# A change to a kernel

A Trainium2 kernel in Tile. Each change is traced through the code before it is run; then its result is given, and at the end why.

## The inputs

From the reference program:

~~~python
D_MODEL = 1024
BATCH = 1
SEQ = 2048
DEPTH = 1
EPS = 1e-6
HG_HEADS = 8
HG_DK = 128
HG_DV = 128
HG_KW = HG_HEADS * HG_DK
HG_WIDTH = HG_HEADS * HG_DV
HG_CHUNK = 64
M2_HEADDIM = 64
M2_WIDTH = D_MODEL
M2_HEADS = M2_WIDTH // M2_HEADDIM
M2_GROUPS = 2
M2_STATE = 128
M2_CONV = 4
M2_CHUNK = 128
M2_CONV_DIM = M2_WIDTH + 2 * M2_GROUPS * M2_STATE
MIX_WIDTH = HG_WIDTH + M2_WIDTH
IN_COLS = 2 * HG_KW + 2 * HG_WIDTH + M2_WIDTH + M2_CONV_DIM + M2_HEADS
kernel_name = "hymba_style_hgrn2_mamba2_hybrid"
_first_inputs = setup_inputs
_narrow_inputs = setup_inputs
~~~

The reference program's inputs, by name, type and shape:

~~~text
x: float32 [1, 2048, 1024]
norm_w: float32 [1, 1024]
w_in: float32 [1, 1024, 6672]
hg_lb_logits: float32 [2, 1024]
hg_norm_w: float32 [1, 1024]
m2_conv_w: float32 [1, 4, 1536]
m2_conv_b: float32 [1, 1536]
m2_dt_bias: float32 [1, 16]
m2_a_log: float32 [1, 16]
m2_d_skip: float32 [1, 16]
m2_norm_w: float32 [1, 1024]
w_out: float32 [1, 2048, 1024]
final_norm_w: float32 [1024]
~~~

## The kernel

This version passes the check below. Parts that the changes do not touch are left out, as marked.

~~~python
from contextlib import ExitStack
import concourse.bass as bass
import concourse.tile as tile
from concourse import mybir
from concourse._compat import with_exitstack
F32 = mybir.dt.float32
F32R = mybir.dt.float32r
I32 = mybir.dt.int32
AF = mybir.ActivationFunctionType
ALU = mybir.AluOpType
AX = mybir.AxisListType
PSUM = bass.MemoryType.PSUM
DRAM = bass.MemoryType.DRAM
P = 128
D = 1024
KT = D // P
S = 2048
TB = 512
NTB = S // TB
WIN = 128
NW = TB // WIN
# ... lines 22 to 24 left out
NCT = 52
PRE = 3
@with_exitstack
def hybrid_layer(ctx, tc, xT, wt, wdt, wout, small, rows, out):
    nc = tc.nc
    V, A, G, T = nc.vector, nc.scalar, nc.gpsimd, nc.tensor
    cp = ctx.enter_context(tc.tile_pool(name="cp", bufs=1))
    wp = ctx.enter_context(tc.tile_pool(name="wp", bufs=2))
    dp = ctx.enter_context(tc.tile_pool(name="dp", bufs=1, space=DRAM))
    pj = ctx.enter_context(tc.tile_pool(name="pj", bufs=2, space=PSUM))
    px = ctx.enter_context(tc.tile_pool(name="px", bufs=6, space=PSUM))
    def bank(name):
        return px.tile([P, TB], F32, tag="mx", name=name)
    ident = cp.tile([P, P], F32, name="ident")
    ones = cp.tile([P, P], F32, name="ones")
    triu = cp.tile([P, P], F32, name="triu")
    G.memset(ones, 1.0)
    G.affine_select(out=ident, in_=ones, pattern=[[-1, P]], compare_op=ALU.is_equal,
                    fill=0.0, base=0, channel_multiplier=1)
# ... lines 44 to 50 stand in the diff
    m2n = sm[:, 32:40]
    cw = sm[:, 40:88].rearrange("p (c j) -> p c j", j=4)
# ... lines 53 to 64 stand in the diff
    wpos = {}
    wtiles = {}
    state = {"next": 0, "att": 0}
    def w_emit(i):
        c = worder[i]
        raw = wp.tile([P, KT, P], F32, tag="raw", bufs=3, name=f"wr{i}")
        state["wdma"] = nc.sync.dma_start(raw, wt[c])
        hi = wp.tile([P, KT, P], F32R, tag="wh", bufs=5, name=f"wh{i}")
        lo = wp.tile([P, KT, P], F32R, tag="wl", bufs=5, name=f"wl{i}")
        A.copy(hi, raw)
        V.tensor_sub(lo, raw, hi.bitcast(F32))
        wtiles[i] = (hi, lo)
    def w_get(i):
        while state["next"] < min(len(worder), i + PRE):
            w_emit(state["next"])
            state["next"] += 1
        return wtiles[i]
# ... lines 82 to 91 stand in the diff
        for w in range(NW):
            V.tensor_scalar(dg[:, w, :], ident, r[:, w:w + 1], None, ALU.mult)
        T.matmul(ps, lhsT=ones, rhs=dg.rearrange("p w t -> p (w t)"), start=True, stop=True)
    lb = cp.tile([P, HG], F32, name="lb")
    oml = cp.tile([P, HG], F32, name="oml")
    lmx = cp.tile([P, HG], F32, name="lmx")
    le = cp.tile([P, HG, 2], F32, name="le")
    V.tensor_tensor(lmx, lbl[:, :, 0], lbl[:, :, 1], op=ALU.max)
    for r in range(2):
        V.tensor_tensor(le[:, :, r], lbl[:, :, r], lmx, op=ALU.subtract)
    A.activation(le, le, AF.Exp)
    V.tensor_tensor(lmx, le[:, :, 0], le[:, :, 1], op=ALU.add)
    V.reciprocal(lmx, lmx)
    V.tensor_tensor(lb, le[:, :, 0], lmx, op=ALU.mult)
    V.tensor_scalar(oml, lb, -1.0, 1.0, ALU.mult, ALU.add)
    negA = cp.tile([P, M2H], F32, name="negA")
    A.activation(negA, rw[:, 16:32], AF.Exp)
    V.tensor_scalar(negA, negA, -1.0, None, ALU.mult)
    md32 = cp.tile([P, 32], F32, name="md32")
# ... lines 111 to 115 left out
    for b in (2, 8):
        nb = 32 // b
        bm = cp.tile([P, nb], F32, name=f"bm{b}")
        V.tensor_reduce(bm, md32.rearrange("p (k r) -> p k r", r=b), axis=AX.X, op=ALU.add)
        bm4 = bm.rearrange("p (g j) -> p g j", j=4)
        m = cp.tile([P, nb // 4, 6, b], F32, name=f"mask{b}")
        for slot, blk in enumerate((0, 1, 2, 1, 0, 0)):
            V.tensor_copy(m[:, :, slot, :], bm4[:, :, blk].unsqueeze(2).broadcast_to([P, nb // 4, b]))
        masks[b] = m.bitcast(I32)
    atts = []
    for i in range(2):
        att = cp.tile([P, NW, P], F32, name=f"att{i}")
        V.memset(att, 0.0)
        atts.append(att)
    hgS = cp.tile([P, HG, P], F32, name="hgS")
    m2S = cp.tile([P, 8, P], F32, name="m2S")
    V.memset(hgS, 0.0)
    V.memset(m2S, 0.0)
    hist = cp.tile([P, 12, 3], F32, name="hist")
    V.memset(hist, 0.0)
    rstg = cp.tile([P, NTB, 2, NW], F32, name="rstg")
    V.memset(rstg, 1.0)
# ... lines 138 to 144 stand in the diff
    V.tensor_add(sel, md32[0:32, 0:16], md32[0:32, 16:32])
    mix_d = [[dp.tile([P, TB], F32, name=f"mixd{e}_{t}") for t in range(NTB)] for e in range(16)]
    rg_d = [dp.tile([32, P], F32, name=f"rgd{t}") for t in range(2)]
    cs_d = [dp.tile([NW * M2H, P], F32, name=f"csd{t}") for t in range(NTB)]
    mid = ExitStack()
    hp = mid.enter_context(tc.tile_pool(name="hp", bufs=2))
    mp = mid.enter_context(tc.tile_pool(name="mp", bufs=2))
    KB2 = 512
    SLOTS = {"t1": (KB2, 2), "t2": (KB2, 2), "t3": (768, 2), "t4": (KB2, 2), "t5": (KB2, 1), "t6": (KB2, 1),
             "t7": (KB2, 1), "t8": (KB2, 1), "t9": (KB2, 3), "ta": (KB2, 2), "mb2": (896, 1), "mb8": (896, 1)}
    def slot(tag, shape, name):
        n, bufs = SLOTS[tag]
        t = mp.tile([P, n], F32, tag=tag, bufs=bufs, name=name)
        m = 1
        for z in shape:
            m *= z
        t = t[:, 0:m]
        if len(shape) == 1:
            return t
# ... lines 164 to 210 stand in the diff
        return ps
    def transpose4(dst_ps, src):
        for w in range(NW):
            T.transpose(dst_ps[:, w * P:(w + 1) * P], src[:, w * P:(w + 1) * P], ident)
    n64 = NW * M2H
    def dt_unit(tb, r):
        def p0():
            hh, hl = hts[tb]
            ps = pj.tile([P, TB], F32, tag="pj", name=f"dt{tb}")
            for n in range(2 * KT):
                T.matmul(ps[0:32, :], lhsT=wd[:, n % KT, :], rhs=(hh, hl)[n // KT][:, n % KT, :],
                         start=(n == 0), stop=(n == 2 * KT - 1))
            r["dT"] = slot("t3", [TB], f"dT{tb}")
            A.copy(r["dT"][0:32, :], ps[0:32, :])
        def st(nm, bufs=1):
            return mp.tile([P, NW, M2H], F32, tag=nm, bufs=bufs, name=f"{nm}{tb}")
        def m0():
            dT = r["dT"]
            pn = bank(f"dtn{tb}")
            for w in range(NW):
                T.matmul(pn[:, w * 16:(w + 1) * 16], lhsT=dT[0:32, w * P:(w + 1) * P], rhs=sel,
                         start=True, stop=True)
            bc = lambda a: a.unsqueeze(1).broadcast_to([P, NW, M2H])
            xd, u, s_, s2, pl = st("xd"), st("du"), st("ds"), st("ds2"), st("dpl")
            dt = st("dt", 2)
            V.tensor_tensor(xd, pn[:, :n64].rearrange("p (w h) -> p w h", h=M2H), bc(dtb), op=ALU.add)
# ... lines 237 to 239 left out
            V.tensor_scalar(s_, u, 2.0, None, ALU.add)
# ... lines 241 to 243 left out
            V.tensor_scalar(pl, s2, 2.0 / 17, 2.0 / 15, ALU.mult, ALU.add)
            for c in (13, 11, 9, 7, 5, 3, 1):
                V.tensor_tensor(pl, pl, s2, op=ALU.mult)
                V.tensor_scalar(pl, pl, 2.0 / c, None, ALU.add)
            V.tensor_tensor(pl, pl, s_, op=ALU.mult)
            V.scalar_tensor_tensor(dt, xd, 0.0, pl, op0=ALU.max, op1=ALU.add)
            a = st("xd")
            V.tensor_tensor(a, dt, bc(negA), op=ALU.mult)
            r["dt"], r["a"] = dt, a
        def m1():
            dt = r["dt"]
            pc = bank(f"cs{tb}")
            af = r["a"].rearrange("p w h -> p (w h)")
            T.matmul(pc[:, 0:n64], lhsT=triu, rhs=af, start=True, stop=True)
            T.matmul(pc[:, n64:2 * n64], lhsT=ones, rhs=af, start=True, stop=True)
            cs, ecl, dec = st("cs", 2), st("ecl", 2), st("dec", 2)
            pcv = pc[:, 0:2 * n64].rearrange("p (z w h) -> p z w h", z=2, h=M2H)
            V.tensor_copy(cs, pcv[:, 0])
            V.tensor_tensor(dec, pcv[:, 1], cs, op=ALU.subtract)
            A.activation(ecl, pcv[:, 1], AF.Exp)
            A.activation(dec, dec, AF.Exp)
            V.tensor_tensor(dec, dec, dt, op=ALU.mult)
            pt = bank(f"cst{tb}")
            T.transpose(pt[0:n64, 0:P], cs.rearrange("p w h -> p (w h)"), ident)
            cst = mp.tile([n64, P], F32, tag="cst", bufs=1, name=f"cst{tb}")
# ... lines 269 to 275 stand in the diff
        G.tensor_copy(u[:, 0:3], hist[:, c, :])
        G.tensor_copy(hist[:, c, :], u[:, TB:TB + 3])
        A.activation(dst, u[:, 3:], AF.Identity, bias=cb_[:, c:c + 1], scale=cw[:, c, 3:4])
        for j in (2, 1, 0):
            V.scalar_tensor_tensor(dst, u[:, j:j + TB], cw[:, c, j:j + 1], dst, op0=ALU.mult, op1=ALU.add)
        A.activation(u[:, 3:], dst, AF.Sigmoid)
        G.tensor_tensor(dst, dst, u[:, 3:], op=ALU.mult)
    def bc_unit(tb, g, ws, r):
        nm = f"{g}_{tb}"
        def p0():
            r["BT"] = slot("t5", [TB], f"BT{nm}")
            conv_silu(proj(hts[tb], w_get(ws[0]), f"pB{nm}"), 8 + g, f"B{nm}", r["BT"])
        def p1():
            r["CT"] = slot("t4", [TB], f"CT{nm}")
            conv_silu(proj(hts[tb], w_get(ws[1]), f"pC{nm}"), 10 + g, f"C{nm}", r["CT"])
        def m0():
            BT, CT = r["BT"], r["CT"]
            pB = bank(f"tB{nm}")
            transpose4(pB, BT)
            Bn = mp.tile([P, NW, P], F32, tag="Bn", bufs=2, name=f"Bn{nm}")
            A.copy(Bn.rearrange("p w n -> p (w n)"), pB)
            pc = bank(f"cb{nm}")
            for w in range(NW):
                sl = slice(w * P, (w + 1) * P)
                T.matmul(pc[:, sl], lhsT=BT[:, sl], rhs=CT[:, sl], start=True, stop=True)
            cbT = mp.tile([P, NW, P], F32, tag="cb", bufs=2, name=f"cbT{nm}")
# ... lines 302 to 308 stand in the diff
        csb = mp.tile([P, NW, 2, P], F32, tag="csb", bufs=2, name=f"csb{nm}")
        src = cs_d[tb].rearrange("(w h) t -> w h t", h=M2H)[:, h0:h0 + 2, :]
        nc.sync.dma_start(csb, src.partition_broadcast(P))
        ecs = mp.tile([P, NW, P], F32, tag="ecsT", bufs=2, name=f"ecs{nm}")
        for i in range(2):
            ps_ = slice(64 * i, 64 * i + 64)
            A.activation(ecs[ps_], csb[ps_, :, i, :], AF.Exp)
        for w in range(NW):
            for i in range(2):
                V.tensor_scalar(csb[:, w, i, :], csb[:, w, i, :], dts["cs"][:, w, h0 + i:h0 + i + 1],
                                0.0, ALU.subtract, ALU.min)
        csf = csb.rearrange("p w h t -> p (w h t)")
# ... lines 321 to 332 stand in the diff
        def p1():
            pz = proj(hts[tb], w_get(ws[1]), f"pz{nm}")
# ... lines 335 to 340 stand in the diff
            xn = slot("t6", [TB], f"xn{nm}")
            A.copy(xn, pxn)
            r["xdt"], xdc = slot("mb2", [TB], f"xdt{nm}"), slot("mb8", [TB], f"xdc{nm}")
            V.tensor_tensor(v4(xdc), v4(xn), sc(dts["dec"]), op=ALU.mult)
            V.tensor_tensor(v4(r["xdt"]), v4(xn), sc(dts["dt"]), op=ALU.mult)
# ... lines 346 to 352 stand in the diff
                T.matmul(pS[:, sl], lhsT=bc["Bn"][:, w, :], rhs=xdc[:, sl], start=True, stop=True)
            St = slot("t9", [NW, P], f"mS{nm}")
            prevs = [carry["S"]]
            for w in range(NW):
                dst = m2S[:, ct, :] if (w == NW - 1 and last) else St[:, w, :]
                for i in range(2):
                    sl = slice(i * 64, i * 64 + 64)
                    V.scalar_tensor_tensor(dst[:, sl], prevs[w][:, sl], dts["ecl"][:, w, h0 + i:h0 + i + 1],
                                           pS[:, w * P + i * 64:w * P + i * 64 + 64],
                                           op0=ALU.mult, op1=ALU.add)
                prevs.append(dst)
            carry["S"] = prevs[NW]
            r["prevs"] = prevs
            pd = bank(f"yd{nm}")
            for w in range(NW):
                for i in range(2):
                    T.matmul(pd[64 * i:64 * i + 64, w * P:(w + 1) * P],
                             lhsT=xdt[:, w * P + i * 64:w * P + i * 64 + 64], rhs=csb[:, w, i, :],
                             start=True, stop=True)
            r["y"] = y = slot("t8", [TB], f"y{nm}")
# ... lines 373 to 379 stand in the diff
                T.matmul(po[:, sl], lhsT=prevs[w], rhs=bc["CT"][:, sl], start=True, stop=True)
            t = ecs.rearrange("p w t -> p (w t)")
            V.tensor_tensor(t, po, t, op=ALU.mult)
            V.tensor_tensor(y, y, t, op=ALU.add)
            V.tensor_tensor(y, y, r["sz"], op=ALU.mult)
            nc.sync.dma_start(mix_d[8 + ct][tb], y)
            if c == 0:
                sq["acc"] = slot("ta", [TB], f"sqa{nm}")
                A.activation(sq["acc"], y, AF.Square)
# ... lines 389 to 400 stand in the diff
        by32 = lambda a: a.rearrange("p (w t) -> p w t", t=32)
        def pf():
            f, k = slot("t1", [TB], f"f{nm}"), slot("t2", [TB], f"k{nm}")
            ps = proj(hts[tb], w_get(ws[0]), f"pf{nm}")
            A.activation(f, ps, AF.Sigmoid)
            A.activation(k, ps, AF.Sigmoid, scale=-1.0)
            V.tensor_scalar(f, f, oml[:, hd:hd + 1], lb[:, hd:hd + 1], ALU.mult, ALU.add)
            V.tensor_scalar(k, k, oml[:, hd:hd + 1], None, ALU.mult)
            r["f"], r["k"] = f, k
        def pq():
            r["mvA"] = mvA = slot("t3", [NQ, 48], f"mvA{nm}")
            ps = proj(hts[tb], w_get(ws[1]), f"pq{nm}")
            mq = mvA[:, :, 0:32]
            A.activation(mq, by32(ps), AF.Sigmoid)
            V.tensor_tensor(mq, by32(ps), mq, op=ALU.mult)
        def pv():
            ps = proj(hts[tb], w_get(ws[2]), f"pv{nm}")
            r["vT"] = slot("t5", [TB], f"vT{nm}")
            A.copy(r["vT"], ps)
        def pg():
            ps = proj(hts[tb], w_get(ws[3]), f"pg{nm}")
            r["sg"] = sg = slot("t4", [TB], f"sg{nm}")
            A.activation(sg, ps, AF.Sigmoid)
            V.tensor_tensor(sg, ps, sg, op=ALU.mult)
        def quarters(ps, cols):
            k = r["k"]
            for w in range(NW):
                for j in range(4):
                    Q = 4 * w + j
                    T.matmul(ps[32 * j:32 * j + 32, 48 * w:48 * w + 48], lhsT=k[:, 32 * Q:32 * Q + 32],
                             rhs=cols(Q), start=True, stop=True)
        def m0():
# ... lines 433 to 439 left out
            psA = bank(f"A{nm}")
            quarters(psA, lambda Q: mvA[:, Q, :])
            r["MB2"] = MB2 = slot("mb2", [64, 7, 2], f"MB2_{nm}")
# ... lines 443 to 446 left out
            r["tot"] = tot = mp.tile([P, 256], F32, tag="tot2", bufs=1, name=f"tot2_{nm}")
# ... lines 448 to 450 left out
            r["atq"] = atq = mp.tile([P, NW, 32], F32, tag="atq", bufs=1, name=f"atq{nm}")
            V.tensor_tensor(k2[:, :, 0], k2[:, :, 0], f2[:, :, 1], op=ALU.mult)
            pA = psA[:, 0:192].rearrange("p (w c) -> p w c", w=NW)
            V.tensor_tensor(atq, pA[:, :, 0:32], md32.unsqueeze(1).broadcast_to([P, NW, 32]), op=ALU.mult)
            V.copy_predicated(atq.rearrange("p w (g r) -> p w g r", r=2)[:, :, :, 1],
                              maskPi.unsqueeze(1).broadcast_to([P, NW, 16]), pA[:, :, 32:48])
        def level(b):
# ... lines 458 to 462 left out
            tb_ = lambda j, n: tt[:, :, j].unsqueeze(2).broadcast_to([P, ng, n])
            V.tensor_tensor(mb[:, :, 4, :], mb[:, :, 3, :], tb_(2, b), op=ALU.mult)
            V.tensor_tensor(mb[:, :, 5:7, :], mb[:, :, 2:5:2, :],
                            tt[:, :, 1].unsqueeze(2).unsqueeze(3).broadcast_to([P, ng, 2, b]), op=ALU.mult)
            ps = bank(f"B{b}_{nm}")
            quarters(ps, lambda Q: mb[:, Q * gq:(Q + 1) * gq, 1:7, :].rearrange("p g s r -> p g (s r)"))
            if b == 2:
                r["MB8"] = MB8 = slot("mb8", [16, 7, 8], f"MB8_{nm}")
                nx = MB8[:, :, 0:4, :].rearrange("p g s (j r) -> p g s j r", r=2)
                src = mb.rearrange("p (g s) j r -> p g s j r", s=4)
                t0 = tot.rearrange("p (g s j) -> p g s j", s=4, j=4)[:, :, :, 0]
                A.copy(nx[:, :, :, 0, :], src[:, :, :, 0, :])
# ... lines 475 to 502 left out
        def m1():
            level(2)
        def m2():
# ... lines 506 to 508 left out
            for j in range(4):
                qs = slice(32 * j, 32 * j + 32)
                G.tensor_copy(att[qs, :, qs], r["atq"][qs])
            pvn = bank(f"vn{nm}")
            transpose4(pvn, r["vT"])
            r["v"] = slot("t6", [TB], f"v{nm}")
            A.copy(r["v"], pvn)
        def m3():
            tot, k, qa, att, v = r["tot"], r["k"], r["qa"], r["att"], r["v"]
            ph = bank(f"H{nm}")
            phw = ph[:, 0:384].rearrange("p (w c) -> p w c", w=NW)
            for w in range(NW):
                for i in range(2):
                    o = w * P + 64 * i
                    T.matmul(phw[64 * i:64 * i + 32, w, 0:32], lhsT=k[:, o:o + 32], rhs=qa[:, o + 32:o + 64],
                             start=True, stop=True)
            t32 = tot.rearrange("p (g j) -> p g j", j=2)
            q32 = qa.rearrange("p (g j r) -> p g j r", j=2, r=32)
            k32 = k.rearrange("p (g j r) -> p g j r", j=2, r=32)
            b32 = lambda j: t32[:, :, j].unsqueeze(2).broadcast_to([P, 8, 32])
            V.tensor_tensor(q32[:, :, 1, :], q32[:, :, 1, :], b32(0), op=ALU.mult)
            V.tensor_tensor(k32[:, :, 0, :], k32[:, :, 0, :], b32(1), op=ALU.mult)
            t64 = mp.tile([P, 8], F32, tag="tot64", bufs=1, name=f"tot64_{nm}")
            V.tensor_tensor(t64, t32[:, :, 0], t32[:, :, 1], op=ALU.mult)
            for w in range(NW):
                o = w * P
                T.matmul(phw[0:64, w, 32:96], lhsT=k[:, o:o + 64], rhs=qa[:, o + 64:o + 128], start=True, stop=True)
            t64v = t64.rearrange("p (g j) -> p g j", j=2)
            q64 = qa.rearrange("p (g j r) -> p g j r", j=2, r=64)
            k64 = k.rearrange("p (g j r) -> p g j r", j=2, r=64)
            b64 = lambda j: t64v[:, :, j].unsqueeze(2).broadcast_to([P, NW, 64])
            V.tensor_tensor(k64[:, :, 0, :], k64[:, :, 0, :], b64(1), op=ALU.mult)
            V.tensor_tensor(q64[:, :, 1, :], q64[:, :, 1, :], b64(0), op=ALU.mult)
            r["tw"] = tw = mp.tile([P, NW], F32, tag="totw", bufs=1, name=f"totw_{nm}")
            V.tensor_tensor(tw, t64v[:, :, 0], t64v[:, :, 1], op=ALU.mult)
            A.copy(att[0:32, :, 32:64], phw[0:32, :, 0:32])
            A.copy(att[64:96, :, 96:128], phw[64:96, :, 0:32])
            A.copy(att[0:64, :, 64:128], phw[0:64, :, 32:96])
            pk = bank(f"kT{nm}")
            transpose4(pk, k)
            r["kn"] = slot("t8", [TB], f"kn{nm}")
            A.copy(r["kn"], pk)
        def m4():
            kn, v, tw, qa, att = r["kn"], r["v"], r["tw"], r["qa"], r["att"]
            pS = bank(f"hS{nm}")
            for w in range(NW):
                sl = slice(w * P, (w + 1) * P)
                T.matmul(pS[:, sl], lhsT=kn[:, sl], rhs=v[:, sl], start=True, stop=True)
            St = slot("t9", [NW, P], f"hSt{nm}")
            prevs = [carry["S"]]
            for w in range(NW):
                dst = hgS[:, hd, :] if (w == NW - 1 and last) else St[:, w, :]
                V.scalar_tensor_tensor(dst, prevs[w], tw[:, w:w + 1], pS[:, w * P:(w + 1) * P],
                                       op0=ALU.mult, op1=ALU.add)
                prevs.append(dst)
            carry["S"] = prevs[NW]
            po = bank(f"o{nm}")
            for w in range(NW):
                sl = slice(w * P, (w + 1) * P)
                T.matmul(po[:, sl], lhsT=att[:, w, :], rhs=v[:, sl], start=True, stop=False)
                T.matmul(po[:, sl], lhsT=qa[:, sl], rhs=prevs[w], start=False, stop=True)
            on = slot("ta", [TB], f"on{nm}")
            ss = mp.tile([P, NW], F32, tag="hss", bufs=2, name=f"hss{nm}")
            A.activation(on, po, AF.Square)
            V.tensor_reduce(ss, on.rearrange("p (w e) -> p w e", w=NW), axis=AX.X, op=ALU.add)
            rr = mp.tile([P, NW], F32, tag="hr", bufs=2, name=f"hr{nm}")
            rstd_cols(rr, ss, P)
            r["on"] = on2 = on
            V.tensor_tensor(on2.rearrange("p (w e) -> p w e", w=NW), po.rearrange("p (w e) -> p w e", w=NW),
                            rr.unsqueeze(2).broadcast_to([P, NW, P]), op=ALU.mult)
        def m5():
            sg = r["sg"]
            poT = bank(f"oT{nm}")
# ... lines 582 to 604 stand in the diff
            wslot[key] = len(worder)
            worder.append(c)
        return wslot[key]
    def hg_phase(half):
        out_ = []
        for hd in range(HG):
            carry = {"S": hgS[:, hd, :]}
            ws = [need(half, c) for c in (8 + hd, hd, 16 + hd, 24 + hd)]
            for i in range(2):
                out_.append((hg_unit, (2 * half + i, hd, ws, carry, i == 1, {})))
            if half == 0 and hd in (3, 5):
                out_.append((stats, (2 if hd == 3 else 3,)))
# ... lines 617 to 647 stand in the diff
        def m0():
            pt = bank(f"rgt{half}")
            T.transpose(pt[0:32, 0:P], rstg.rearrange("p a g w -> p (a g w)"), ident)
# ... lines 651 to 733 stand in the diff
    import concourse.bacc as _bacc
    from concourse.bass_utils import run_bass_kernel_spmd as _run
    c = np.ascontiguousarray
    x, w_in, w_out = np.asarray(x), np.asarray(w_in), np.asarray(w_out)
    xT = c(x[0].reshape(NTB, TB, KT, P).transpose(0, 3, 2, 1))
    w = w_in[0]
    wt = c(w[:, :NCT * P].reshape(KT, P, NCT, P).transpose(2, 1, 0, 3))
    wdt = c(w[:, NCT * P:].reshape(KT, P, 16).transpose(1, 0, 2))
    wo = c(w_out[0].reshape(16, P, KT, P))
    pk = lambda a: np.asarray(a).reshape(-1, P).T
    small = c(np.concatenate([
        pk(norm_w[0]),
# ... lines 746 to 751 left out
    rows = c(np.concatenate([np.asarray(m2_dt_bias[0]), np.asarray(m2_a_log[0]), np.asarray(m2_d_skip[0])]))
    arrays = {"xT": xT, "wt": wt, "wdt": wdt, "wout": wo, "small": small, "rows": rows}
    nc = _bacc.Bacc("TRN2", target_bir_lowering=False, num_devices=1)
    args = [nc.dram_tensor(n, a.shape, mybir.dt.from_np(a.dtype), kind="ExternalInput").ap()
            for n, a in arrays.items()]
    args.append(nc.dram_tensor("outT", (NTB, P, KT, TB), F32, kind="ExternalOutput").ap())
    with tile.TileContext(nc) as tc:
        hybrid_layer(tc, *args)
    r = _run(nc, [arrays], core_ids=[0])
    o = r.results[0]["outT"]
    return c(o.transpose(0, 3, 2, 1).reshape(1, S, D))
~~~

## The check

Each version is built for the chip and then run in the instruction-level simulator with its race detector on. The run must end, and the outputs must be finite and agree with the reference within bounds. A version can fail by a data race, a semaphore race, a deadlock, NaN or inf, wrong values, a read of memory that it has not written, or a refusal by the build. The simulator fills memory that was never written with NaN and refuses most reads of bytes that still belong to an earlier tile. Tile gives a tile its slot at its first write; tiles of one tag take their slots in the order in which the code first writes them, while other ready work may be reordered; a deadlock over slots is found when the kernel is built.

## Change 1, to the kernel above

~~~diff
--- before.py
+++ after.py
@@ -44,7 +44,7 @@
     G.affine_select(out=triu, in_=ones, pattern=[[1, P]], compare_op=ALU.is_ge,
                     fill=0.0, base=0, channel_multiplier=-1)
     sm = cp.tile([P, 108], F32, name="sm")
-    nc.sync.dma_start(sm, small)
+    nc.scalar.dma_start(sm, small)
     nw = sm[:, 0:8]
     lbl = sm[:, 8:24].rearrange("p (h r) -> p h r", r=2)
     hgn = sm[:, 24:32]
@@ -53,12 +53,12 @@
     cb_ = sm[:, 88:100]
     fnw = sm[:, 100:108]
     rw = cp.tile([P, 48], F32, name="rw")
-    nc.sync.dma_start(rw, rows.partition_broadcast(P))
+    nc.gpsimd.dma_start(rw, rows.partition_broadcast(P))
     dtb = rw[:, 0:16]
     dsk = cp.tile([P, 8], F32, name="dsk")
     rsk = rows[32:48].rearrange("(c h) -> h c", h=2)
     for i in range(2):
-        nc.sync.dma_start(dsk[64 * i:64 * i + 64, :], rsk[i].partition_broadcast(64))
+        nc.gpsimd.dma_start(dsk[64 * i:64 * i + 64, :], rsk[i].partition_broadcast(64))
     mhalf = cp.tile([P, 8], F32, name="mhalf")
     G.memset(mhalf, -0.5)
     worder = []
@@ -82,10 +82,10 @@
     def rstd_cols(r, ss, n):
         G.tensor_scalar(r, ss, 1.0 / n, EPS, ALU.mult, ALU.add)
         G.tensor_tensor(r, r, mhalf[:, :NW], op=ALU.pow)
-    def ss_cols(acc, ps):
+    def ss_cols(acc, ps, k=0, n=1):
         for w in range(NW):
             T.matmul(ps[:, 2 * w:2 * w + 2], lhsT=acc[:, w * P:(w + 1) * P], rhs=ones[:, 0:2],
-                     start=True, stop=True)
+                     start=(k == 0 and w == 0), stop=(k == n - 1))
         return ps[:, 0:2 * NW].rearrange("p (w r) -> p w r", r=2)[:, :, 0]
     def bcast_cols(r, pool, ps, name):
         dg = pool.tile([P, NW, P], F32, tag="pacc", bufs=2, name=f"dg_{name}")
@@ -138,7 +138,7 @@
     rsx = cp.tile([P, NTB, NW], F32, name="rsx")
     wd = cp.tile([P, KT, 32], F32R, name="wd")
     wdr = cp.tile([P, KT, 16], F32, name="wdr")
-    nc.sync.dma_start(wdr, wdt)
+    nc.gpsimd.dma_start(wdr, wdt)
     A.copy(wd[:, :, 0:16], wdr)
     V.tensor_sub(wd[:, :, 16:32], wdr, wd[:, :, 0:16].bitcast(F32))
     sel = cp.tile([32, 16], F32, name="sel")
@@ -164,47 +164,76 @@
         names = "abcd"[:len(shape)]
         return t.rearrange(f"p ({' '.join(names)}) -> p {' '.join(names)}",
                            **{c: v for c, v in zip(names[1:], shape[1:])})
-    def stats(tb):
-        acc = hp.tile([P, TB], F32, tag="pacc", bufs=2, name=f"pacc{tb}")
-        for c in range(4):
-            xr = wp.tile([P, 2, TB], F32, tag="raw", bufs=3, name=f"xa{tb}_{c}")
-            nc.sync.dma_start(xr, xT[tb, :, 2 * c:2 * c + 2, :])
-            A.activation(xr, xr, AF.Square)
-            if c == 0:
-                V.tensor_add(acc, xr[:, 0, :], xr[:, 1, :])
-            else:
-                for k in range(2):
-                    V.tensor_add(acc, acc, xr[:, k, :])
-        ssv = ss_cols(acc, bank(f"ss{tb}"))
+    hts = {}
+    def first_load(tb, tags):
+        xs = []
+        for k, tag in enumerate(tags):
+            t = slot(tag, [TB], f"x{tb}_{k}")
+            nc.sync.dma_start(t, xT[tb, :, k, :])
+            xs.append(t)
+        return xs
+    def ss_to_rstd(tb, ssv):
         ssb = hp.tile([P, NW], F32, tag="ssb", bufs=2, name=f"ssb{tb}")
         V.tensor_copy(ssb, ssv)
         rstd_cols(rsx[:, tb, :], ssb, D)
+    def stats_pe(tb, xs):
+        ps = bank(f"ss{tb}")
+        for k in range(KT):
+            sq = hp.tile([P, TB], F32, tag="pacc", bufs=2, name=f"sq{tb}_{k}")
+            A.activation(sq, xs[k], AF.Square)
+            ssv = ss_cols(sq, ps, k, KT)
+        ss_to_rstd(tb, ssv)
+    def stats(tb, xs=None):
+        acc = hp.tile([P, TB], F32, tag="pacc", bufs=2, name=f"pacc{tb}")
+        if xs is not None:
+            for k in range(KT):
+                if k == 0:
+                    A.activation(acc, xs[k], AF.Square)
+                    continue
+                sq = slot("t3", [TB], f"sq{tb}_{k}")
+                A.activation(sq, xs[k], AF.Square)
+                G.tensor_tensor(acc, acc, sq, op=ALU.add)
+        else:
+            for c in range(4):
+                xr = wp.tile([P, 2, TB], F32, tag="raw", bufs=3, name=f"xa{tb}_{c}")
+                nc.sync.dma_start(xr, xT[tb, :, 2 * c:2 * c + 2, :])
+                A.activation(xr, xr, AF.Square)
+                if c == 0:
+                    V.tensor_add(acc, xr[:, 0, :], xr[:, 1, :])
+                else:
+                    for k in range(2):
+                        V.tensor_add(acc, acc, xr[:, k, :])
+        ss_to_rstd(tb, ss_cols(acc, bank(f"ss{tb}")))
     def after_w():
         return tc.issue_after(state["wdma"].ins) if "wdma" in state else ExitStack()
-    def prep(tb):
+    def prep(tb, xs=None):
         ps = bank(f"hb{tb}")
         bcast_cols(rsx[:, tb, :], hp, ps, f"h{tb}")
         rs = hp.tile([P, TB], F32, tag="pacc", bufs=2, name=f"prs{tb}")
         A.copy(rs, ps)
         hh = hp.tile([P, KT, TB], F32R, tag="hh", name=f"hh{tb}")
         hl = hp.tile([P, KT, TB], F32R, tag="hl", name=f"hl{tb}")
+        E = V if tb == 0 else G
         for c in range(4):
-            xr = wp.tile([P, 2, TB], F32, tag="raw", bufs=3, name=f"xb{tb}_{c}")
-            with after_w():
-                nc.sync.dma_start(xr, xT[tb, :, 2 * c:2 * c + 2, :])
+            if xs is None:
+                xr = wp.tile([P, 2, TB], F32, tag="raw", bufs=3, name=f"xb{tb}_{c}")
+                with after_w():
+                    nc.sync.dma_start(xr, xT[tb, :, 2 * c:2 * c + 2, :])
+                xk = [xr[:, 0, :], xr[:, 1, :]]
+            else:
+                xk = xs[2 * c:2 * c + 2]
             for k in range(2):
                 kk = 2 * c + k
-                V.scalar_tensor_tensor(xr[:, k, :], xr[:, k, :], nw[:, kk:kk + 1], rs,
-                                       op0=ALU.mult, op1=ALU.mult)
-            A.copy(hh[:, 2 * c:2 * c + 2, :], xr)
-            V.tensor_sub(hl[:, 2 * c:2 * c + 2, :], xr, hh[:, 2 * c:2 * c + 2, :].bitcast(F32))
+                V.scalar_tensor_tensor(xk[k], xk[k], nw[:, kk:kk + 1], rs, op0=ALU.mult, op1=ALU.mult)
+                A.copy(hh[:, kk, :], xk[k])
+                E.tensor_tensor(hl[:, kk, :], xk[k], hh[:, kk, :].bitcast(F32), op=ALU.subtract)
         hts[tb] = (hh, hl)
     def proj(h, w, name):
         hh, hl = h
         wh, wl = w
         ps = pj.tile([P, TB], F32, tag="pj", name=name)
         n = 0
-        for a, b in ((wh, hh), (wh, hl), (wl, hh)):
+        for a, b in ((wh, hh), (wl, hh), (wh, hl)):
             for k in range(KT):
                 T.matmul(ps, lhsT=a[:, k, :], rhs=b[:, k, :], start=(n == 0), stop=(n == 23))
                 n += 1
@@ -269,7 +298,7 @@
             A.copy(cst, pt[0:n64, 0:P])
             nc.sync.dma_start(cs_d[tb], cst)
             r.update(cs=cs, ecl=ecl, dec=dec)
-        return [p0], [m0, m1]
+        return [p0], [(2, m0), (4, m1)]
     def conv_silu(ps, c, name, dst):
         u = slot("t3", [TB + 3], f"u_{name}")
         A.copy(u[:, 3:], ps)
@@ -302,7 +331,7 @@
             V.tensor_tensor(cbT, pc.rearrange("p (w t) -> p w t", w=NW),
                             triu.unsqueeze(1).broadcast_to([P, NW, P]), op=ALU.mult)
             r["Bn"], r["cb"] = Bn, cbT
-        return [p0, p1], [m0]
+        return [p0, p1], [(3, m0)]
     def m2_decay(tb, ct, dts, cbT):
         nm = f"{ct}_{tb}"
         h0 = 2 * ct
@@ -321,12 +350,14 @@
         A.activation(csf, csf, AF.Exp)
         V.tensor_tensor(csb, csb, cbT.unsqueeze(2).broadcast_to([P, NW, 2, P]), op=ALU.mult)
         return csb, ecs
-    def m2_unit(tb, g, c, ws, bc, dts, dcy, sq, carry, last, r):
+    def m2_unit(tb, g, c, ws, bcs, dts_, sq, carry, last, r):
         ct = 4 * g + c
+        bc = bcs[tb]
         nm = f"{ct}_{tb}"
         h0 = 2 * ct
         v4 = lambda a: a.rearrange("p (w h e) -> p w h e", w=NW, h=2)
         sc = lambda a: a[:, :, h0:h0 + 2].unsqueeze(3).broadcast_to([P, NW, 2, 64])
+        dts = dts_[tb]
         def p0():
             r["xs"] = slot("t1", [TB], f"xs{nm}")
             conv_silu(proj(hts[tb], w_get(ws[0]), f"px{nm}"), ct, f"x{nm}", r["xs"])
@@ -335,6 +366,8 @@
             r["sz"] = sz = slot("t2", [TB], f"sz{nm}")
             A.activation(sz, pz, AF.Sigmoid)
             V.tensor_tensor(sz, pz, sz, op=ALU.mult)
+            for t in ((tb,) if ct == 0 else (tb, tb + 1) if tb % 2 == 0 else ()):
+                r["dcy"][t] = m2_decay(t, ct, dts_[t], bcs[t]["cb"])
         def m0():
             pxn = bank(f"xn{nm}")
             transpose4(pxn, r["xs"])
@@ -346,7 +379,7 @@
             r["xdc"] = xdc
         def m1():
             xdc, xdt = r["xdc"], r["xdt"]
-            csb, _ = dcy()
+            csb, _ = r["dcy"][tb]
             pS = bank(f"S{nm}")
             for w in range(NW):
                 sl = slice(w * P, (w + 1) * P)
@@ -373,7 +406,7 @@
             V.scalar_tensor_tensor(y, r["xs"], dsk[:, ct:ct + 1], pd, op0=ALU.mult, op1=ALU.add)
         def m2():
             y, prevs = r["y"], r["prevs"]
-            _, ecs = dcy()
+            _, ecs = r["dcy"][tb]
             po = bank(f"yo{nm}")
             for w in range(NW):
                 sl = slice(w * P, (w + 1) * P)
@@ -389,12 +422,12 @@
             else:
                 A.activation(t, y, AF.Square)
                 G.tensor_tensor(sq["acc"], sq["acc"], t, op=ALU.add)
-            if c == 3:
-                ssv = ss_cols(sq["acc"], bank(f"mss{nm}"))
-                ss = mp.tile([P, NW], F32, tag="mss", bufs=2, name=f"mss{nm}")
-                V.tensor_copy(ss, ssv)
-                rstd_cols(rstg[:, tb, g, :], ss, 512)
-        return [p0, p1], [m0, m1, m2]
+        def m3():
+            ssv = ss_cols(sq["acc"], bank(f"mss{nm}"))
+            ss = mp.tile([P, NW], F32, tag="mss", bufs=2, name=f"mss{nm}")
+            V.tensor_copy(ss, ssv)
+            rstd_cols(rstg[:, tb, g, :], ss, 512)
+        return [p0, p1], [(3, m0), (4, m1), (5, m2)] + ([(6, m3)] if c == 3 else [])
     NQ = 4 * NW
     def hg_unit(tb, hd, ws, carry, last, r):
         nm = f"{hd}_{tb}"
@@ -582,23 +615,25 @@
             transpose4(poT, r["on"])
             V.scalar_tensor_tensor(sg, poT, hgn[:, hd:hd + 1], sg, op0=ALU.mult, op1=ALU.mult)
             nc.sync.dma_start(mix_d[hd][tb], sg)
-        return [pf, pq, pv, pg], [m0, m1, m2, m3, m4, m5]
-    hts = {}
-    todo = []
+        return [pf, pq, pv, pg], [(3, m0), (4, m1), (5, m2), (6, m3), (7, m4), (8, m5)]
     pend = []
     count = {"p": 0}
-    def run(unit):
-        ps, ms = unit
-        for p in ps:
-            p()
-            count["p"] += 1
-            flush(count["p"])
-        for i, m in enumerate(ms):
-            pend.append((count["p"] + 1 + i, m))
     def flush(upto):
         while pend and pend[0][0] <= upto:
             pend.pop(0)[1]()
-    wcols, wslot = [], {}
+    def plan(stages, base):
+        pend.extend((base + due, m) for due, m in stages)
+        pend.sort(key=lambda z: z[0])
+    def step(p):
+        p()
+        count["p"] += 1
+        flush(count["p"])
+    def run(unit):
+        ps, ms = unit
+        plan(ms, count["p"])
+        for p in ps:
+            step(p)
+    wslot = {}
     def need(half, c):
         key = (half, c)
         if key not in wslot:
@@ -617,31 +652,30 @@
         return out_
     def m2_phase(half):
         out_ = []
-        tbs = (2 * half, 2 * half + 1)
+        t0, t1 = tbs = (2 * half, 2 * half + 1)
         dts = {tb: {} for tb in tbs}
         for g in range(2):
             ws = [need(half, 48 + g), need(half, 50 + g)]
             bcs, sq = {tb: {} for tb in tbs}, {tb: {} for tb in tbs}
-            for tb in tbs:
-                if g == 0:
-                    out_.append((dt_unit, (tb, dts[tb])))
-                out_.append((bc_unit, (tb, g, ws, bcs[tb])))
-            order = [(c, tb) for c in range(4) for tb in tbs]
-            if half == 0 and g == 1:
-                order = order[:4] + [(2, tbs[0]), (3, tbs[0]), (2, tbs[1]), (3, tbs[1])]
-            carrys = {}
-            for c, tb in order:
+            units = {}
+            for c in range(4):
                 ct = 4 * g + c
                 w2 = [need(half, 40 + ct), need(half, 32 + ct)]
-                carry = carrys.setdefault(c, {"S": m2S[:, ct, :]})
-                cell = {}
-                def dcy(tb=tb, ct=ct, g=g, bcs=bcs, cell=cell):
-                    if "v" not in cell:
-                        cell["v"] = m2_decay(tb, ct, dts[tb], bcs[tb]["cb"])
-                    return cell["v"]
-                out_.append((m2_unit, (tb, g, c, w2, bcs[tb], dts[tb], dcy, sq[tb], carry, tb == tbs[1], {})))
-                if half == 0 and g == 1 and c == 3:
-                    out_.append((prep, (tb + 2,)))
+                carry = {"S": m2S[:, ct, :]}
+                dcy = {}
+                for tb in tbs:
+                    units[c, tb] = (m2_unit, (tb, g, c, w2, bcs, dts, sq[tb], carry, tb == t1, {"dcy": dcy}))
+            pre = {tb: ([(dt_unit, (tb, dts[tb]))] if g == 0 else []) + [(bc_unit, (tb, g, ws, bcs[tb]))]
+                   for tb in tbs}
+            if g == 0:
+                out_ += pre[t0] + [units[0, t0]] + pre[t1] + [units[0, t1]]
+            else:
+                out_ += pre[t0] + pre[t1] + [units[0, t0], units[0, t1]]
+            out_ += [units[1, t0], units[1, t1]]
+            if half == 0 and g == 1:
+                out_ += [units[2, t0], units[3, t0], (prep, (t0 + 2,)), units[2, t1], units[3, t1], (prep, (t1 + 2,))]
+            else:
+                out_ += [units[2, t0], units[2, t1], units[3, t0], units[3, t1]]
         out_.append((rg_store, (half,)))
         return out_
     def rg_store(half):
@@ -651,83 +685,146 @@
             rgs = mp.tile([32, P], F32, tag="cst", bufs=1, name=f"rgs{half}")
             A.copy(rgs, pt[0:32, 0:P])
             nc.sync.dma_start(rg_d[half], rgs)
-        return [], [lambda: None, lambda: None, m0]
+        return [], [(6, m0)]
     jobs = hg_phase(0) + m2_phase(0) + m2_phase(1) + hg_phase(1)
-    stats(0)
-    prep(0)
-    w_get(0)
-    first = True
-    for fn, args in jobs:
+    x0 = first_load(0, ("t1", "t1", "t2", "t2", "t4", "t4", "t6", "t7"))
+    w_emit(0)
+    w_emit(1)
+    state["next"] = 2
+    x1 = first_load(1, ("mb2", "mb8", "t8", "ta", "ta", "t9", "t9", "t9"))
+    stats_pe(0, x0)
+    prep(0, x0)
+    for i, (fn, args) in enumerate(jobs[:-2]):
         if fn in (stats, prep):
             fn(*args)
             continue
         run(fn(*args))
-        if first:
-            first = False
-            stats(1)
-            prep(1)
-    flush(1 << 30)
-    mid.close()
-    op = ctx.enter_context(tc.tile_pool(name="op", bufs=2))
-    wos = []
-    def wo_get(e):
-        if e == len(wos):
-            raw = wp.tile([P, KT, P], F32, tag="raw", bufs=3, name=f"wor{e}")
-            nc.sync.dma_start(raw, wout[e])
-            if e < 5:
-                hi = wp.tile([P, KT, P], F32R, tag="wh", bufs=5, name=f"woh{e}")
-                lo = wp.tile([P, KT, P], F32R, tag="wl", bufs=5, name=f"wol{e}")
-            else:
-                hi = op.tile([P, KT, P], F32R, tag="woh", bufs=11, name=f"woh{e}")
-                lo = op.tile([P, KT, P], F32R, tag="wol", bufs=11, name=f"wol{e}")
-            A.copy(hi, raw)
-            V.tensor_sub(lo, raw, hi.bitcast(F32))
-            wos.append((hi, lo))
-        return wos[e]
-    for tb in range(NTB):
-        xo = op.tile([P, KT, TB], F32, tag="xo", bufs=1, name=f"xo{tb}")
-        nc.sync.dma_start(xo, xT[tb])
-        pss = [(pj.tile([P, TB], F32, tag="pj", name=f"po{tb}_{d}") if d < 2 else bank(f"po{tb}_{d}"))
-               for d in range(KT)]
-        for e in range(16):
-            wh, wl = wo_get(e)
-            mr = op.tile([P, TB], F32, tag="mr", bufs=2, name=f"mr{tb}_{e}")
-            nc.sync.dma_start(mr, mix_d[e][tb])
+        if i == 0:
+            stats(1, x1)
+            prep(1, x1)
+    (pa, ma), (pb, mb_) = [fn(*args) for fn, args in jobs[-2:]]
+    plan(ma, count["p"])
+    plan(mb_, count["p"] + 3)
+    for p in (pa[0], pa[1], pa[2], pb[0], pb[1], pb[2], pa[3], pb[3]):
+        step(p)
+    wos = {}
+    def wo_get(e, pool, bufs):
+        raw = wp.tile([P, KT, P], F32, tag="raw", bufs=3, name=f"wor{e}")
+        nc.sync.dma_start(raw, wout[e])
+        hi = pool.tile([P, KT, P], F32R, tag="wh", bufs=bufs, name=f"woh{e}")
+        lo = pool.tile([P, KT, P], F32R, tag="wl", bufs=bufs, name=f"wol{e}")
+        A.copy(hi, raw)
+        V.tensor_sub(lo, raw, hi.bitcast(F32))
+        wos[e] = (hi, lo)
+    mixes, rgbs = {}, {}
+    def mix_get(tb, e):
+        mr = wp.tile([P, 2, TB], F32, tag="raw", bufs=3, name=f"mr{tb}_{e}")
+        for i in range(2):
+            nc.sync.dma_start(mr[:, i, :], mix_d[e + i][tb])
+        if e >= 8:
             if e in (8, 12):
                 rgb = op.tile([P, NW, P], F32, tag="rgb", bufs=2, name=f"rgb{tb}_{e}")
                 r0 = (tb * 2 + (e - 8) // 4) * NW
                 nc.sync.dma_start(rgb, rg_d[tb // 2][r0:r0 + NW, :].partition_broadcast(P))
-            if e >= 8:
-                V.scalar_tensor_tensor(mr, mr, m2n[:, e - 8:e - 7], rgb.rearrange("p w t -> p (w t)"),
+                rgbs[tb] = rgb.rearrange("p w t -> p (w t)")
+            for i in range(2):
+                V.scalar_tensor_tensor(mr[:, i, :], mr[:, i, :], m2n[:, e - 8 + i:e - 7 + i], rgbs[tb],
                                        op0=ALU.mult, op1=ALU.mult)
-            mh = op.tile([P, TB], F32R, tag="mh", bufs=4, name=f"mh{tb}_{e}")
-            ml = op.tile([P, TB], F32R, tag="ml", bufs=4, name=f"ml{tb}_{e}")
-            A.copy(mh, mr)
-            V.tensor_sub(ml, mr, mh.bitcast(F32))
-            for d in range(KT):
-                for n, (a, b) in enumerate(((wh, mh), (wh, ml), (wl, mh))):
-                    T.matmul(pss[d], lhsT=a[:, d, :], rhs=b, start=(e == 0 and n == 0), stop=(e == 15 and n == 2))
-        acc = op.tile([P, TB], F32, tag="oacc", bufs=1, name=f"oacc{tb}")
-        for d in range(KT):
-            V.tensor_tensor(xo[:, d, :], pss[d], xo[:, d, :], op=ALU.add)
-            if d == 0:
-                A.activation(acc, xo[:, 0, :], AF.Square)
-            else:
-                sq = op.tile([P, TB], F32, tag="osq", bufs=1, name=f"osq{tb}_{d}")
-                A.activation(sq, xo[:, d, :], AF.Square)
-                V.tensor_add(acc, acc, sq)
-        ssv = ss_cols(acc, pss[KT - 1])
+        mh = wp.tile([P, 2, TB], F32R, tag="wh", bufs=5, name=f"mh{tb}_{e}")
+        ml = wp.tile([P, 2, TB], F32R, tag="wl", bufs=5, name=f"ml{tb}_{e}")
+        A.copy(mh, mr)
+        V.tensor_sub(ml, mr, mh.bitcast(F32))
+        for i in range(2):
+            mixes[tb, e + i] = (mh[:, i, :], ml[:, i, :])
+    def out_mm(tb, e, ds_):
+        wh, wl = wos[e]
+        mh, ml = mixes[tb, e]
+        for d in ds_:
+            for n, (a, b) in enumerate(((wh, mh), (wl, mh), (wh, ml))):
+                T.matmul(pss[d], lhsT=a[:, d, :], rhs=b, start=(e == 0 and n == 0), stop=(e == 15 and n == 2))
+    def acc_bank(tb, d):
+        return pj.tile([P, TB], F32, tag="pj", name=f"po{tb}_{d}") if d < 2 else bank(f"po{tb}_{d}")
+    pss = {d: acc_bank(0, d) for d in range(5)}
+    early = range(5)
+    def early_step(e):
+        if e % 2 == 0:
+            mix_get(0, e)
+        wo_get(e, wp, 5)
+        out_mm(0, e, early)
+    for e in range(3):
+        step(lambda e=e: early_step(e))
+    flush(1 << 30)
+    mid.close()
+    op = ctx.enter_context(tc.tile_pool(name="op", bufs=2))
+    xos, accs = {}, {}
+    def finish_a(tb):
+        ssv = ss_cols(accs[tb], bks[tb])
+        finish_r(tb, ssv)
+    def finish_r(tb, ssv):
         ssb = op.tile([P, NW], F32, tag="ossb", bufs=2, name=f"ossb{tb}")
         V.tensor_copy(ssb, ssv)
         r = op.tile([P, NW], F32, tag="or", bufs=2, name=f"or{tb}")
         rstd_cols(r, ssb, D)
-        bcast_cols(r, op, pss[KT - 1], f"f{tb}")
+        accs[tb] = r
+    def finish_b(tb):
+        ps, xo = bks[tb], xos[tb]
+        bcast_cols(accs[tb], op, ps, f"f{tb}")
         rs = op.tile([P, TB], F32, tag="ors", bufs=1, name=f"ors{tb}")
-        A.copy(rs, pss[KT - 1])
+        A.copy(rs, ps)
         for d in range(KT):
             V.scalar_tensor_tensor(xo[:, d, :], xo[:, d, :], fnw[:, d:d + 1], rs, op0=ALU.mult, op1=ALU.mult)
             if d % 2 == 1:
                 nc.sync.dma_start(out[tb, :, d - 1:d + 1, :], xo[:, d - 1:d + 1, :])
+    bks = {}
+    for tb in range(NTB):
+        if tb:
+            pss = {d: acc_bank(tb, d) for d in range(KT)}
+        else:
+            pss.update({d: acc_bank(0, d) for d in range(5, KT)})
+            for e in range(3):
+                out_mm(0, e, range(5, KT))
+        for e in range(16):
+            if tb == 0 and e < 3:
+                continue
+            if e % 2 == 0:
+                mix_get(tb, e)
+            if e not in wos:
+                wo_get(e, op, 13)
+            out_mm(tb, e, range(KT))
+            if tb and e == 2:
+                finish_a(tb - 1)
+            if tb and e == 4:
+                finish_b(tb - 1)
+            if e == 6:
+                xos[tb] = op.tile([P, KT, TB], F32, tag="xo", bufs=1, name=f"xo{tb}")
+                nc.sync.dma_start(xos[tb], xT[tb])
+        xo = xos[tb]
+        lastb = tb == NTB - 1
+        bks[tb] = pss[0] if lastb else pss[KT - 1]
+        if not lastb:
+            accs[tb] = op.tile([P, TB], F32, tag="oacc", bufs=1, name=f"oacc{tb}")
+        for d in range(KT):
+            V.tensor_tensor(xo[:, d, :], pss[d], xo[:, d, :], op=ALU.add)
+            sq = op.tile([P, TB], F32, tag="osq", bufs=2, name=f"osq{tb}_{d}")
+            if lastb:
+                A.activation(sq, xo[:, d, :], AF.Square)
+                ssv = ss_cols(sq, bks[tb], d, KT)
+                A.activation(xo[:, d, :], xo[:, d, :], AF.Copy, scale=fnw[:, d:d + 1])
+            elif d == 0:
+                A.activation(accs[tb], xo[:, 0, :], AF.Square)
+            else:
+                A.activation(sq, xo[:, d, :], AF.Square)
+                V.tensor_add(accs[tb], accs[tb], sq)
+    finish_r(tb, ssv)
+    bcast_cols(accs[tb], op, bks[tb], f"f{tb}")
+    rs = op.tile([P, TB], F32, tag="ors", bufs=1, name=f"ors{tb}")
+    A.copy(rs, bks[tb])
+    for d in range(KT):
+        if d % 3 == 2:
+            G.tensor_tensor(xo[:, d, :], xo[:, d, :], rs, op=ALU.mult)
+        else:
+            V.tensor_tensor(xo[:, d, :], xo[:, d, :], bks[tb], op=ALU.mult)
+        (nc.sync, nc.scalar)[d % 2].dma_start(out[tb, :, d, :], xo[:, d, :])
 def kernel(x, norm_w, w_in, hg_lb_logits, hg_norm_w, m2_conv_w, m2_conv_b, m2_dt_bias,
            m2_a_log, m2_d_skip, m2_norm_w, w_out, final_norm_w):
     import numpy as np
~~~

### Trace

1. Hunks in order.
 - Constant loads `sm`, `rw`, `dsk`, `wdr` move from the sync queue to the scalar and gpsimd queues.
 - `ss_cols` gains `k, n`; start only at `k == 0 and w == 0`.
 - `first_load`, `stats_pe`, `stats(tb, xs)`, `prep(tb, xs)`: x tiles in mp tags; `sq` in t3 or pacc; `hl` per k on V or G; `proj` order changed.
 - Stage lists become `(due, m)` pairs for dt, bc, m2 and hg units.
 - `m2_unit` takes dicts, calls `m2_decay` in p1 (tags csb, ecsT), and gains m3.
 - `plan`/`step`/`run` replace the old `run`; `m2_phase` and `rg_store` are re-ordered.
 - The driver gains `x0`, `x1`, and the last two hg units are interleaved.
 - The out projection mixes in tags raw/wh/wl, starts early on five banks, and delays finish_a/finish_b; the last block accumulates into `pss[0]`.

2. Constant loads. They are plain copies with equal dtypes. `A.copy(wd[:, :, 0:16], wdr)` and the other readers follow by tile dependency. Closed.

3. `ss_cols`. Does one start suffice for four column pairs? The Trainium skill's PSUM page says a first matmul clears the bits of the whole bank over the quadrants written, and a later one overwrites where the bit is clear. With w=0 starting, w=1..3 overwrite at k=0 and add at k≥1. Each call has its own bank or one already read out. As to the bits, closed by `start=(k == 0 and w == 0)`.

4. Block 0 start. `x0` takes t1×2, t2×2, t4×2, t6, t7. `stats_pe(0, x0)` and `prep(0, x0)` come before any unit, so all readers of `x0` precede the next writers of those tags. `sq` rotates through two pacc slots, each read by its own matmuls. Closed.

5. Block 1 start. `x1` is loaded into `("mb2", "mb8", "t8", "ta", "ta", "t9", "t9", "t9")`. `SLOTS` gives mb2 one buffer and mb8 one buffer, so `x1[0]` owns mb2 until its last reader. That reader is in `prep(1, x1)`: after `V.scalar_tensor_tensor(xk[k], xk[k], nw..., rs, ...)` and `A.copy(hh[:, kk, :], xk[k])`, the `E.tensor_tensor` that subtracts into `hl`. Question: does anything before that call, in code order, need mb2?

6. The first job by hand. `run` calls `plan(ms, count["p"])` with count 0. The hg list is `[(3, m0), (4, m1), ...]`. Step 1 runs pf, step 2 pq, step 3 pv and then flush(3), which runs m0; step 4 runs pg and then flush(4), which runs m1. Only then does the driver test `if i == 0: stats(1, x1); prep(1, x1)`. The old `run` used `count + 1 + i`, so m0 of the first unit was due at 5, after stats(1) and prep(1).

7. What m0 and m1 take. m0 has `slot("mb2", [64, 7, 2], ...)`: a second mb2 tile, whose first write needs `x1[0]` released. m1 is `level(2)`, which writes `mb[:, :, 4, :]`, then `ps = bank(f"B{b}_{nm}")` and `quarters(ps, lambda Q: mb[...])`. The lines binding `mb` are left out, but with b=2 the use of `mb` to fill MB8 (`src = mb.rearrange(...)`, `A.copy(nx..., src...)`) leaves MB2 as the operand. So the first write of bank B2 waits for MB2, hence for `x1[0]`'s release.

8. Could stats(1) and prep(1) simply be scheduled first? Their release path is:
 - `prep` needs `rs`, from bank hb1, from `rsx[:, 1, :]`.
 - `rsx[:, 1, :]` comes from `ss_to_rstd(tb, ss_cols(acc, bank(f"ss{tb}")))`.
 - bank ss1 has tag "mx", the same tag as B2.
 In code order the mx tiles are ss0, hb0, A, B2, then ss1, hb1. Tiles of one tag are first written in code order, so ss1 cannot be first written before B2, although free slots among the six exist.

9. The ring: MB2's first write waits for `x1[0]`; `x1[0]` waits for prep(1); prep(1) waits for ss1; ss1 waits behind B2; B2 waits for MB2. MB8, written in the same m1, waits for `x1[1]` likewise. Is t3 a way out or a second block? mvA holds one of two t3 slots and `sq1_k` cycles through the other, so t3 neither blocks nor frees the ring. The order in step 8 closes it.

10. Is the ring peculiar to block 1? Later stats calls pass no `xs` and use tag raw, so it exists only here, at job 0.

11. m2 units. For ct=0 at t0, dt has base 0, bc base 1 and the unit base 3 (relative). After the unit's p0, flush(4) runs dt m1 and bc m0, so p1 finds `cs` and `cb`. For ct=4 both bc stages are due by the first unit's p0. In half 0, g=1, decays for (3,t0) and (3,t1) are issued before m1 of (2,t1), whose csb still holds a slot. That reader depends on no later csb tile but that of (3,t0), which takes the slot that m1 of (2,t0) frees, so scheduling can run it before the csb of (3,t1). rg_store's due +6 follows the last m3, at +4 from that count. Closed.

12. Interleaved last units. The a stages fall at 3..8, the b stages at 6..11. At 6 the stable sort puts m3a before m0b; vT a is read at 5 before pv b at 6; v a is read at 7 before m2b at 8. The three early steps consume 9..11. Three mx banks are held by po0_2..4, leaving three, and m4 needs two. Closed for the printed lines.

13. Out projection. Weights 0..2 keep three of five wh slots; mix pairs rotate through two. po{tb+1}_7 needs the slot of po{tb}_7 until finish_b; finish_a and finish_b depend on no matmul of that new bank, and they first write no mx tile, so the scheduler can place them ahead. In the last block `pss[0]` is read into `xo` before `ss_cols` restarts it. The final V multiply has one PSUM input, and the G multiply reads only SBUF. Closed.

14. Weighing. The only fault followed to the end is the ring of step 9. It does not depend on timing, because it rests on mb2's single buffer and on first-write order in mx. Its weak point is the left-out binding of `mb`. The forecast is a slot deadlock, found when the kernel is built, in the first hg unit against stats(1) and prep(1).

Verdict before the run: it deadlocks (chance of passing: 17 in 100).

### Result

The version deadlocked.

~~~text
DeadlockException: Deadlock detected!
Tile wh5_482 (needed by I-484, InstTensorCopy from kernel.py::74) is waiting for a slot of tag 'wh' of pool 'wp' (bufs=5); all of that tag's slots are held by wh0_235, wh1_241, wh2_353, wh3_389, wh4_422.
Tile wr8_1035 (needed by I-1036, InstDMACopy from kernel.py::71) is waiting for a slot of tag 'raw' of pool 'wp' (bufs=3); all of that tag's slots are held by wr5_480, wr6_893, wr7_971.
Tile MB2_0_0_471 (needed by I-472, InstTensorTensor from kernel.py::479) is waiting for a slot of tag 'mb2' of pool 'mp' (bufs=1); all of that tag's slots are held by x1_0_245.
If the tiles on a line above must be live at the same time, raise bufs= for their tag or give some of them another tag.
  line 855, in kernel: with tile.TileContext(nc) as tc:
~~~

## Why change 1 failed

Another version passed the same check. Against the failing version (the hunks that bear on the fault; 4 others are left out):

~~~diff
--- before.py
+++ after.py
@@ -167,30 +167,37 @@
     hts = {}
     def first_load(tb, tags):
         xs = []
-        for k, tag in enumerate(tags):
-            t = slot(tag, [TB], f"x{tb}_{k}")
-            nc.sync.dma_start(t, xT[tb, :, k, :])
-            xs.append(t)
+        for tag in tags:
+            k = len(xs)
+            if tag in SLOTS:
+                t = slot(tag, [TB], f"x{tb}_{k}").unsqueeze(1)
+            elif tag == "csb":
+                t = mp.tile([P, 2, TB], F32, tag=tag, bufs=2, name=f"x{tb}_{k}")
+            else:
+                t = mp.tile([P, 1, TB], F32, tag=tag, bufs=2, name=f"x{tb}_{k}")
+            n = t.shape[1]
+            nc.sync.dma_start(t, xT[tb, :, k:k + n, :])
+            xs += [t[:, i, :] for i in range(n)]
         return xs
-    def ss_to_rstd(tb, ssv):
-        ssb = hp.tile([P, NW], F32, tag="ssb", bufs=2, name=f"ssb{tb}")
-        V.tensor_copy(ssb, ssv)
-        rstd_cols(rsx[:, tb, :], ssb, D)
+    def x_rstd(tb, ssv):
+        r = rsx[:, tb, :]
+        V.tensor_copy(r, ssv)
+        rstd_cols(r, r, D)
     def stats_pe(tb, xs):
         ps = bank(f"ss{tb}")
         for k in range(KT):
-            sq = hp.tile([P, TB], F32, tag="pacc", bufs=2, name=f"sq{tb}_{k}")
+            sq = mp.tile([P, TB], F32, tag="cb", bufs=2, name=f"sq{tb}_{k}")
             A.activation(sq, xs[k], AF.Square)
             ssv = ss_cols(sq, ps, k, KT)
-        ss_to_rstd(tb, ssv)
+        x_rstd(tb, ssv)
     def stats(tb, xs=None):
-        acc = hp.tile([P, TB], F32, tag="pacc", bufs=2, name=f"pacc{tb}")
+        acc = hp.tile([P, TB], F32, tag="pacc", bufs=1, name=f"pacc{tb}")
         if xs is not None:
             for k in range(KT):
                 if k == 0:
                     A.activation(acc, xs[k], AF.Square)
                     continue
-                sq = slot("t3", [TB], f"sq{tb}_{k}")
+                sq = mp.tile([P, TB], F32, tag="cb", bufs=2, name=f"sq{tb}_{k}")
                 A.activation(sq, xs[k], AF.Square)
                 G.tensor_tensor(acc, acc, sq, op=ALU.add)
         else:
@@ -691,7 +698,7 @@
     w_emit(0)
     w_emit(1)
     state["next"] = 2
-    x1 = first_load(1, ("mb2", "mb8", "t8", "ta", "ta", "t9", "t9", "t9"))
+    x1 = first_load(1, ("csb", "csb", "ecsT", "ecsT", "Bn", "Bn"))
     stats_pe(0, x0)
     prep(0, x0)
     for i, (fn, args) in enumerate(jobs[:-2]):
~~~

The message names `MB2_0_0` waiting for the only `mb2` slot, held by `x1_0`.

The new `x1 = first_load(1, ("mb2", "mb8", "t8", ...))` parks block 1's input there. Its last use is in `prep(1, x1)`, which stands after job 0. The new `plan(ms, count["p"])` with `(3, m0), (4, m1)` moves the first unit's m0 and m1 inside job 0, after pv and pg, so MB2 is wanted before `stats(1, x1)` and `prep(1, x1)`.

Those calls could run early but for tag `mx`. m1's `B2` bank comes before `ss1` in code, and the stated rule is that tiles of one tag are first written in code order. `B2` needs MB2, MB2 needs `x1_0` freed, and that needs `ss1`, behind `B2`. The `mx` link is likely: the message does not name it.

The `wh5` and `wr8` lines follow from this: `wh0` serves unit (1, hd 0) too, which needs `hts[1]`; `wr5` then cannot be freed by `wh5`'s copy.

Before the change m0 was due at 5, after `prep(1)`.

The repair's tags `("csb", "csb", "ecsT", "ecsT", "Bn", "Bn")`, with the extended `first_load`, hold the eight rows in tags that first serve the Mamba units, all later than `prep(1)`. MB2 then waits on nothing, a cure although `B2` still precedes `ss1`.

On a chip. The build stops while the instructions are being ordered, so no program exists and nothing reaches a chip.

The trace in hindsight. The forecast was right. Steps 5 to 9 decided it: due counts 3 and 4 against `prep(1, x1)` placed after job 0, the single `mb2` buffer, and the `mx` order. The message confirms that `x1_0` holds `mb2` and blocks `MB2_0_0`; it names neither `B2` nor `ss1`, so step 8's link stays likely. Step 7 rested on the left-out binding of `mb`, as step 14 said. The secondary waits on `wh` and `raw` were not listed. The doubts in steps 11 to 13 are settled in favour of the code so far as the passing version keeps those lines.

To carry over. When a tile is parked early in a borrowed single-buffer tag and stages are also moved earlier, check that every reader of the parked tile can run before that tag's next tile is needed, counting first-write order in every other tag those readers use.
